# Moving one odd-layer gate tile earlier, reordering the even-layer conv tiles, retiming the x0 spills and first-head work, and issuing several reloads from gpsimd

A Trainium2 kernel in Tile, reviewed for correctness before it was run.

## The reference

~~~python
import math
import jax, jax.numpy as jnp
from jax import lax
import numpy as np
D_MODEL = 2048
BATCH = 1
SEQ = 128
DEPTH = 2
DEC_BATCH = 1
DEC_SEQ = 512
PAST_LEN = 256
GRID_W = 64
HEAD_DIM = 128
Q_BLOCK = 128
WINDOW = 128
ROPE_THETA = 10000.0
EPS = 1e-6
NEG_INF = -1e30
N_EVEN = (DEPTH + 1) // 2
N_ODD = DEPTH // 2
MIX_W = D_MODEL
HALF_W = MIX_W // 2
A_HEADS = HALF_W // HEAD_DIM
A_KV = A_HEADS // 4
A_GROUP = A_HEADS // A_KV
A_W = A_HEADS * HEAD_DIM
A_KV_W = A_KV * HEAD_DIM
B_W = HALF_W
C_HEADS = HALF_W // (2 * HEAD_DIM)
C_V_DIM = 2 * HEAD_DIM
C_QK_W = 2 * C_HEADS * HEAD_DIM
C_W = C_HEADS * C_V_DIM
D_HEADS = HALF_W // HEAD_DIM
D_KV = D_HEADS // 4
D_GROUP = D_HEADS // D_KV
D_W = D_HEADS * HEAD_DIM
D_KV_W = D_KV * HEAD_DIM
EVEN_SPLIT = (A_W, A_KV_W, A_KV_W, A_W, B_W, B_W, B_W, B_W)
ODD_SPLIT = (C_QK_W, C_QK_W, C_W, C_W, D_W, D_KV_W, D_KV_W, D_W)
EVEN_IN = sum(EVEN_SPLIT)
ODD_IN = sum(ODD_SPLIT)
kernel_name = 'hybrid_diffusion_prefix_trunk_step'
def rms_norm(x, g):
    xf = x.astype(jnp.float32)
    y = xf * lax.rsqrt(jnp.mean(xf * xf, axis=-1, keepdims=True) + EPS)
    return y.astype(x.dtype) * g
def modulation(cond, w, b):
    m = jax.nn.silu(cond) @ w + b
    if m.ndim == 2:
        m = m[:, None, :]
    return jnp.split(m, 3, axis=-1)
def split_cols(p, sizes):
    idx = [int(s) for s in np.cumsum(sizes)[:-1]]
    return jnp.split(p, idx, axis=-1)
def axial_rope_tables(n_tokens):
    rows = n_tokens // GRID_W
    row = jnp.repeat(jnp.arange(rows), GRID_W)
    col = jnp.tile(jnp.arange(GRID_W), rows)
    n_freq = HEAD_DIM // 4
    inv = ROPE_THETA ** (-jnp.arange(n_freq, dtype=jnp.float32) / n_freq)
    ang = jnp.stack([row[:, None] * inv, col[:, None] * inv], axis=1)
    return jnp.cos(ang), jnp.sin(ang)
def apply_rope(x, cos, sin):
    shp = x.shape
    xr = x.reshape(shp[:-1] + (2, 2, HEAD_DIM // 4))
    x1, x2 = xr[..., 0, :], xr[..., 1, :]
    c = cos.astype(x.dtype)
    s = sin.astype(x.dtype)
    out = jnp.stack([x1 * c - x2 * s, x1 * s + x2 * c], axis=-2)
    return out.reshape(shp)
def q_heads(x, n_kv, group):
    b, t, _ = x.shape
    return x.reshape(b, t, n_kv, group, HEAD_DIM).transpose(0, 2, 3, 1, 4)
def kv_heads(x, n_kv):
    b, t, _ = x.shape
    return x.reshape(b, t, n_kv, HEAD_DIM).transpose(0, 2, 1, 3)
def merge_heads(o):
    b, k, g, t, d = o.shape
    return o.transpose(0, 3, 1, 2, 4).reshape(b, t, k * g * d)
def softmax_with_sink(s, sink):
    sk = jnp.broadcast_to(sink, s.shape[:-1] + (1,))
    return jax.nn.softmax(jnp.concatenate([sk, s], axis=-1), axis=-1)[..., 1:]
def attend(q, k, v, sink=None):
    b, nk, g, t, d = q.shape
    nb = t // Q_BLOCK
    qb = jnp.moveaxis(q.reshape(b, nk, g, nb, Q_BLOCK, d), 3, 0)
    scale = d ** -0.5
    def one_block(qi):
        s = jnp.einsum('bkgqd,bksd->bkgqs', qi, k).astype(jnp.float32) * scale
        if sink is None:
            p = jax.nn.softmax(s, axis=-1)
        else:
            p = softmax_with_sink(s, sink.astype(jnp.float32)[None, :, :, None, None])
        return jnp.einsum('bkgqs,bksv->bkgqv', p.astype(v.dtype), v)
    o = lax.map(one_block, qb)
    return jnp.moveaxis(o, 0, 3).reshape(b, nk, g, t, v.shape[-1])
def band_blocks(x, nb):
    b, nk, t, d = x.shape
    xp = jnp.pad(x, ((0, 0), (0, 0), (WINDOW, WINDOW), (0, 0))).reshape(b, nk, nb + 2, WINDOW, d)
    return jnp.concatenate([xp[:, :, :-2], xp[:, :, 1:-1], xp[:, :, 2:]], axis=3)
def banded_attend(q, k, v, k_ctx, v_ctx, sink):
    b, nk, g, t, d = q.shape
    nb = t // WINDOW
    qb = q.reshape(b, nk, g, nb, WINDOW, d)
    kb = band_blocks(k, nb)
    vb = band_blocks(v, nb)
    scale = d ** -0.5
    s_ctx = jnp.einsum('bkgnqd,bksd->bkgnqs', qb, k_ctx).astype(jnp.float32) * scale
    s_band = jnp.einsum('bkgnqd,bknsd->bkgnqs', qb, kb).astype(jnp.float32) * scale
    blk = jnp.arange(nb)[:, None, None]
    qpos = blk * WINDOW + jnp.arange(WINDOW)[None, :, None]
    kpos = (blk - 1) * WINDOW + jnp.arange(3 * WINDOW)[None, None, :]
    valid = (jnp.abs(kpos - qpos) <= WINDOW) & (kpos >= 0) & (kpos < t)
    s_band = jnp.where(valid, s_band, NEG_INF)
    n_ctx = k_ctx.shape[2]
    p = softmax_with_sink(jnp.concatenate([s_ctx, s_band], axis=-1),
                          sink.astype(jnp.float32)[None, :, :, None, None, None]).astype(v.dtype)
    o = (jnp.einsum('bkgnqs,bksv->bkgnqv', p[..., :n_ctx], v_ctx)
         + jnp.einsum('bkgnqs,bknsv->bkgnqv', p[..., n_ctx:], vb))
    return o.reshape(b, nk, g, t, d)
def gated_short_conv(u, gate_b, gate_c, w):
    z = gate_c * u
    zp = jnp.pad(z, ((0, 0), (1, 1), (0, 0)))
    conv = zp[:, :-2] * w[0] + zp[:, 1:-1] * w[1] + zp[:, 2:] * w[2]
    return gate_b * conv
def even_mixer(h, w_in, w_out, qn, kn, sink, conv_w, ctx=None, rope=None):
    qa, ka, va, ga, ub, bb, cb, gb = split_cols(h @ w_in, EVEN_SPLIT)
    q = rms_norm(q_heads(qa, A_KV, A_GROUP), qn)
    k = rms_norm(kv_heads(ka, A_KV), kn)
    v = kv_heads(va, A_KV)
    sink_g = sink.reshape(A_KV, A_GROUP)
    if ctx is None:
        o = attend(q, k, v, sink_g)
        new = (k, v)
    else:
        cos, sin = rope
        o = banded_attend(apply_rope(q, cos, sin), apply_rope(k, cos, sin), v, ctx[0], ctx[1], sink_g)
        new = None
    y_a = merge_heads(o) * jax.nn.silu(ga)
    y_b = gated_short_conv(ub, bb, cb, conv_w) * jax.nn.silu(gb)
    return jnp.concatenate([y_a, y_b], axis=-1) @ w_out, new
def odd_mixer(h, w_in, w_out, cqn, ckn, c_lam, c_on, dqn, dkn, lam_init, ctx=None, rope=None):
    cq, ck, cv, cg, dq, dk, dv, dg = split_cols(h @ w_in, ODD_SPLIT)
    b, t, _ = h.shape
    cq = rms_norm(cq.reshape(b, t, 2, C_HEADS, HEAD_DIM).transpose(0, 2, 3, 1, 4), cqn)
    ck = rms_norm(ck.reshape(b, t, 2, C_HEADS, HEAD_DIM).transpose(0, 2, 3, 1, 4), ckn)
    cv = cv.reshape(b, t, C_HEADS, C_V_DIM).transpose(0, 2, 1, 3)
    q_d = rms_norm(q_heads(dq, D_KV, D_GROUP), dqn)
    k_d = rms_norm(kv_heads(dk, D_KV), dkn)
    v_d = kv_heads(dv, D_KV)
    if ctx is None:
        ck_all, cv_all, dk_all, dv_all = ck, cv, k_d, v_d
        new = (ck, cv, k_d, v_d)
    else:
        cos, sin = rope
        cq = apply_rope(cq, cos, sin)
        q_d = apply_rope(q_d, cos, sin)
        ck_all = jnp.concatenate([ctx[0], apply_rope(ck, cos, sin)], axis=3)
        cv_all = jnp.concatenate([ctx[1], cv], axis=2)
        dk_all = jnp.concatenate([ctx[2], apply_rope(k_d, cos, sin)], axis=2)
        dv_all = jnp.concatenate([ctx[3], v_d], axis=2)
        new = None
    lf = c_lam.astype(jnp.float32)
    lam = jnp.exp(jnp.sum(lf[0] * lf[1])) - jnp.exp(jnp.sum(lf[2] * lf[3])) + lam_init
    o1 = attend(cq[:, 0][:, :, None], ck_all[:, 0], cv_all)[:, :, 0]
    o2 = attend(cq[:, 1][:, :, None], ck_all[:, 1], cv_all)[:, :, 0]
    o_c = rms_norm(o1 - lam.astype(o1.dtype) * o2, c_on) * (1.0 - lam_init)
    y_c = o_c.transpose(0, 2, 1, 3).reshape(b, t, C_W) * jax.nn.silu(cg)
    y_d = merge_heads(attend(q_d, dk_all, dv_all)) * jax.nn.silu(dg)
    return jnp.concatenate([y_c, y_d], axis=-1) @ w_out, new
def setup_inputs(seed: int = 0) -> dict:
    key = jax.random.key(seed)
    ks = jax.random.split(key, 32)
    def nrm(k, shape, scale):
        return jax.random.normal(k, shape, jnp.float32) * scale
    def gain(k, shape):
        return 1.0 + nrm(k, shape, 0.05)
    return {
        'x_prompt': nrm(ks[0], (BATCH, SEQ, D_MODEL), 1.0),
        'x_sample': nrm(ks[1], (DEC_BATCH, DEC_SEQ, D_MODEL), 1.0),
        'cache_a_k': nrm(ks[2], (DEC_BATCH, N_EVEN, A_KV, PAST_LEN, HEAD_DIM), 1.0),
        'cache_a_v': nrm(ks[3], (DEC_BATCH, N_EVEN, A_KV, PAST_LEN, HEAD_DIM), 1.0),
        'cache_c_k': nrm(ks[4], (DEC_BATCH, N_ODD, 2, C_HEADS, PAST_LEN, HEAD_DIM), 1.0),
        'cache_c_v': nrm(ks[5], (DEC_BATCH, N_ODD, C_HEADS, PAST_LEN, C_V_DIM), 1.0),
        'cache_d_k': nrm(ks[6], (DEC_BATCH, N_ODD, D_KV, PAST_LEN, HEAD_DIM), 1.0),
        'cache_d_v': nrm(ks[7], (DEC_BATCH, N_ODD, D_KV, PAST_LEN, HEAD_DIM), 1.0),
        'c': nrm(ks[8], (DEC_BATCH, D_MODEL), 1.0),
        'c_ctx': nrm(ks[9], (D_MODEL,), 1.0),
        'norm_g': gain(ks[10], (DEPTH, D_MODEL)),
        'ada_w': nrm(ks[11], (DEPTH, D_MODEL, 3 * D_MODEL), 0.5 * D_MODEL ** -0.5),
        'ada_b': nrm(ks[12], (DEPTH, 3 * D_MODEL), 0.01),
        'ev_w_in': nrm(ks[13], (N_EVEN, D_MODEL, EVEN_IN), D_MODEL ** -0.5),
        'ev_w_out': nrm(ks[14], (N_EVEN, MIX_W, D_MODEL), MIX_W ** -0.5),
        'a_q_norm': gain(ks[15], (N_EVEN, HEAD_DIM)),
        'a_k_norm': gain(ks[16], (N_EVEN, HEAD_DIM)),
        'a_sink': nrm(ks[17], (N_EVEN, A_HEADS), 0.5),
        'b_conv': nrm(ks[18], (N_EVEN, 3, B_W), 0.5),
        'od_w_in': nrm(ks[19], (N_ODD, D_MODEL, ODD_IN), D_MODEL ** -0.5),
        'od_w_out': nrm(ks[20], (N_ODD, MIX_W, D_MODEL), MIX_W ** -0.5),
        'c_q_norm': gain(ks[21], (N_ODD, HEAD_DIM)),
        'c_k_norm': gain(ks[22], (N_ODD, HEAD_DIM)),
        'c_lambda': nrm(ks[23], (N_ODD, 4, HEAD_DIM), 0.1),
        'c_out_norm': gain(ks[24], (N_ODD, C_V_DIM)),
        'd_q_norm': gain(ks[25], (N_ODD, HEAD_DIM)),
        'd_k_norm': gain(ks[26], (N_ODD, HEAD_DIM)),
    }
def reference(x_prompt, x_sample, cache_a_k, cache_a_v, cache_c_k, cache_c_v, cache_d_k, cache_d_v,
              c, c_ctx, norm_g, ada_w, ada_b, ev_w_in, ev_w_out, a_q_norm, a_k_norm, a_sink, b_conv,
              od_w_in, od_w_out, c_q_norm, c_k_norm, c_lambda, c_out_norm, d_q_norm, d_k_norm):
    rope = axial_rope_tables(x_sample.shape[1])
    xp, xs = x_prompt, x_sample
    a_k, a_v, c_k, c_v, d_k, d_v = [], [], [], [], [], []
    for layer in range(DEPTH):
        sh_p, sc_p, gt_p = modulation(c_ctx, ada_w[layer], ada_b[layer])
        sh_s, sc_s, gt_s = modulation(c, ada_w[layer], ada_b[layer])
        hp = rms_norm(xp, norm_g[layer]) * (1.0 + sc_p) + sh_p
        hs = rms_norm(xs, norm_g[layer]) * (1.0 + sc_s) + sh_s
        i = layer // 2
        if layer % 2 == 0:
            w = (ev_w_in[i], ev_w_out[i], a_q_norm[i], a_k_norm[i], a_sink[i], b_conv[i])
            out_p, (kc, vc) = even_mixer(hp, *w)
            out_s, _ = even_mixer(hs, *w, ctx=(cache_a_k[:, i], cache_a_v[:, i]), rope=rope)
            a_k.append(kc)
            a_v.append(vc)
        else:
            lam_init = 0.8 - 0.6 * math.exp(-0.3 * layer)
            w = (od_w_in[i], od_w_out[i], c_q_norm[i], c_k_norm[i], c_lambda[i], c_out_norm[i],
                 d_q_norm[i], d_k_norm[i], lam_init)
            out_p, (ckc, cvc, dkc, dvc) = odd_mixer(hp, *w)
            out_s, _ = odd_mixer(hs, *w, ctx=(cache_c_k[:, i], cache_c_v[:, i], cache_d_k[:, i], cache_d_v[:, i]),
                                 rope=rope)
            c_k.append(ckc)
            c_v.append(cvc)
            d_k.append(dkc)
            d_v.append(dvc)
        xp = xp + gt_p * out_p
        xs = xs + gt_s * out_s
    return (xp, xs, jnp.stack(a_k, axis=1), jnp.stack(a_v, axis=1), jnp.stack(c_k, axis=1),
            jnp.stack(c_v, axis=1), jnp.stack(d_k, axis=1), jnp.stack(d_v, axis=1))
_drawn_inputs = setup_inputs
def setup_inputs(seed=0):
    import zlib
    import numpy as np
    out = dict(_drawn_inputs(seed))
    spreads = {}
    factors = {'cache_a_k': 8.0,
     'cache_a_v': 7.487,
     'cache_c_k': 3.386,
     'cache_c_v': 2.824,
     'cache_d_k': 8.0,
     'cache_d_v': 8.0,
     'ada_b': 3.876,
     'a_q_norm': 8.0,
     'a_sink': 64.0,
     'c_q_norm': 8.0,
     'c_out_norm': 8.0,
     'd_q_norm': 8.0}
    for name, (base, spread) in spreads.items():
        noise = np.random.default_rng([zlib.crc32(name.encode()), seed]).standard_normal(out[name].shape)
        drawn = base * np.exp(spread * noise) if base else spread * noise
        out[name] = __import__('jax').numpy.asarray(drawn.astype(out[name].dtype))
    for name, factor in factors.items():
        out[name] = (out[name] * factor).astype(out[name].dtype)
    return out
~~~

## The kernel before

This version passed the check below.

Parts that the change does not touch are left out, as marked.

~~~python
import math
from contextlib import ExitStack
import ml_dtypes
import numpy as np
import concourse.bass as bass
import concourse.tile as tile
from concourse import mybir
from concourse._compat import with_exitstack
F32 = mybir.dt.float32
F32R = mybir.dt.float32r
BF16 = mybir.dt.bfloat16
AF = mybir.ActivationFunctionType
ALU = mybir.AluOpType
AX = mybir.AxisListType
PSUM = bass.MemoryType.PSUM
DRAM = bass.MemoryType.DRAM
P = 128
D = 2048
KT = D // P
NS = 512
NP = 128
NT = NS + NP
HALF = NT // 2
CTX = 256
EPS = 1e-6
DONE = object()
LAM_INIT = 0.8 - 0.6 * math.exp(-0.3 * 1)
SCALE = P ** -0.5
SPLIT = slice(NS, NT)
EV = {n: o for n, o in zip(("q", "k", "v", "g", "u", "b", "c", "h"),
                           (0, 1024, 1280, 1536, 2560, 3584, 4608, 5632))}
OD = {n: o for n, o in zip(("cq", "ck", "cv", "cg", "dq", "dk", "dv", "dg"),
                           (0, 1024, 2048, 3072, 4096, 5120, 5376, 5632))}
P_BUFS = 4
W_BUFS = 4
TRANS = [0, 1, 4, 5, 6, 7]
GRACE = 3
RAW_AHEAD = 5
SPLIT_AHEAD = 3
FILL0 = 1.68
@with_exitstack
def trunk_kernel(ctx: ExitStack, tc: tile.TileContext, I: dict, O: dict):
    nc = tc.nc
    V, A, PE, G = nc.vector, nc.scalar, nc.tensor, nc.gpsimd
    const = ctx.enter_context(tc.tile_pool(name="const", bufs=1))
    hpool = ctx.enter_context(tc.tile_pool(name="h", bufs=1))
    wpool = ctx.enter_context(tc.tile_pool(name="w", bufs=W_BUFS))
    small = ctx.enter_context(tc.tile_pool(name="small", bufs=4))
    dram = ctx.enter_context(tc.tile_pool(name="scratch", bufs=1, space=DRAM))
    pproj = ctx.enter_context(tc.tile_pool(name="pproj", bufs=1, space=PSUM))
    pS = ctx.enter_context(tc.tile_pool(name="pS", bufs=1, space=PSUM))
    pT = ctx.enter_context(tc.tile_pool(name="pT", bufs=2, space=PSUM))
    def psT():
        return pT.tile([P, 512], F32, tag="T", name="T")
# ... lines 55 to 57 left out
    def open_pool(name):
        pools[name] = tc.tile_pool(name=name, bufs=1, reuse_waits="tile")
# ... lines 60 to 62 left out
    SIZE = {"xr": (NT, 3), "w8": (KT // 2 * P, 4), "sx": (KT // 2 * P, 1), "sf": (KT // 2 * P, 1)}
    def lay_out(tags):
        for tag in tags.split():
            n, bufs = SIZE.get(tag, (6 * HALF, 1))
            pools["cur"].tile([P, n], F32, tag=tag, name=tag, bufs=bufs)
    ident = const.tile([P, P], F32, name="ident")
    half = const.tile([P, 8], F32, name="half")
    V.memset(half, -0.5)
    sT = const.tile([P, KT, 32], F32, name="sT")
    V.memset(sT, 0.0)
    vec = const.tile([P, 160], F32, name="vec")
    open_pool("start")
    sp = pre = pools["cur"]
    rows_a = wpool.tile([P, P], F32, tag="raw", name="rows_a")
    def x_load(b):
        src = I["x_sample"][0, b * P:(b + 1) * P, :] if b < 4 else I["x_prompt"][0]
        ts = []
        for g in range(2):
            ts.append(hpool.tile([P, 1024], F32, tag=f"h{15 - 2 * b - g}", name="xb"))
# ... lines 82 to 89 left out
    rows_b = wpool.tile([P, P], F32, tag="raw", name="rows_b")
# ... lines 91 to 95 left out
    ada_t = [pre.tile([P, 2048], F32, name=f"ada{i}") for i in range(4)]
    ada_sb = pre.tile([P, 512], F32, name="ada_sb")
    h_t = [pre.tile([P, NT], F32, name=f"ht{i}") for i in range(2)]
    th = wpool.tile([32, P], F32, tag="raw", name="th")
# ... lines 100 to 111 left out
    ones = const.tile([P, 32], F32, name="ones")
    V.memset(ones, 1.0)
    mod = [const.tile([P, 48, 2], F32, name=f"mod{l}") for l in range(2)]
    gsc = [const.tile([P, KT, 2], F32, name=f"gsc{l}") for l in range(2)]
    hgt = [const.tile([P, KT, 2], F32, name=f"hgt{l}") for l in range(2)]
    nhgt = [const.tile([P, KT, 2], F32, name=f"nhgt{l}") for l in range(2)]
# ... lines 118 to 133 left out
    def ada_on_pe(l, cb, h=0, n=4):
# ... lines 135 to 149 left out
        red = small.tile([P, n, 2], F32, tag="red", name="red", bufs=2)
# ... lines 151 to 154 left out
    def ada_on_dve(blocks):
        for l, cb in blocks:
            ap = pools["ada"]
            acc = [ap.tile([P, 1024], F32, tag=f"acc{c}", name=f"acc{c}", bufs=1) for c in range(2)]
            for kt in range(KT):
                w = ap.tile([P, 1024], F32, tag="adaw", name="adaw", bufs=3)
# ... lines 161 to 168 left out
            for b in range(2):
# ... lines 170 to 174 left out
                sb = ap.tile([P, 256], F32, tag="sb", name="ada_sb2", bufs=1)
# ... lines 176 to 188 left out
    def new_h(k):
        t = hpool.tile([P, 2, NT], F32R, tag=f"h{k}", name=f"h{k}")
        hs[k], ht[k] = (t[:, 0, :], t[:, 1, :]), t
        return hs[k]
    def load_raw(w_ap, col, qd, js=(0, 4)):
        raw = wpool.tile([P, js[1] - js[0], P], F32, tag="raw", name="raw")
# ... lines 195 to 198 left out
    def split_w(raw):
        wh = wpool.tile(raw.shape, F32R, tag="wh", name="wh")
        wl = wpool.tile(raw.shape, F32R, tag="wl", name="wl")
# ... lines 202 to 204 left out
    HV = ((0, slice(0, HALF)), (1, slice(HALF, NT)))
    last_mm = [None]
    def proj_q(pp, part, qd, pos, halves=HV, alone=False, js=(0, 4)):
        wh, wl = part
        for half_i, sl in halves:
# ... lines 210 to 217 left out
    FIFTHS = (7, 13, 19, 26, 32)
# ... lines 219 to 230 left out
    def new_pp(i):
        if i == 2:
            t = pS.tile([P, 1024], F32, tag="S", name="Sp")
            return t[:, 0:512], t[:, 512:1024]
        return tuple(pproj.tile([P, 512], F32, tag=f"p{h}{i}", name=f"p{h}") for h in "ab")
# ... lines 236 to 261 left out
    def run_tiles(jobs, w_ap, make_h, fill=None, rate=0.0, ahead=None, order=(0, 1, 2, 3), before=None,
                  last=None, by_half=False, mid=False, trans=[], grace=0, cut=None, summed=None, led=None, freed=None,
                  n_lead=3):
        if trans:
            lp = tc.tile_pool(name="lead", bufs=1, side="right")
            lead_pool = lp.__enter__()
            sums = {n: lead_pool.tile([P, NT], F32, name=f"sum{n}") for n in trans}
# ... lines 269 to 379 left out
    def run_pairs(cols, w_ap, mov, room, begin, out, tail):
        ap = pools["cur"]
        W8 = KT // 2
        def load8(tag, col, k0, bufs):
            t = ap.tile([P, W8, P], F32, tag=tag, name=tag, bufs=bufs)
# ... lines 385 to 397 left out
        def operand(p, name):
# ... lines 399 to 401 left out
            if name == "N5":
                x = st8["x"] = ap.tile([P, W8, P], F32, tag="sx", name="sx", bufs=1)
# ... lines 404 to 406 left out
            if name == "P6":
                V.tensor_add(st8["x"], st8["x"], a("A11"))
                f = st8["f"] = ap.tile([P, W8, P], F32, tag="sf", name="sf", bufs=1)
# ... lines 410 to 419 left out
        MOV = {"Q1": "B11", "N5": "T1", "P6": "T2", "Q2": "B21", "P7": "T3", "Q3": "B22", "P4": "T4"}
        BANK = {"N5": "pb0", "Q3": "pb0", "Q2": "pb1"}
# ... lines 422 to 451 left out
        for i, (p, name) in enumerate(seq):
            bank, rows_, new = BANK.get(name, f"pa{(p + 1) % 2}"), mov[MOV[name]], name in ("Q1", "N5", "Q2")
            if new:
                banks[bank] = pproj.tile([P, 512], F32, tag=bank, name="pq")[:, 0:HALF]
# ... lines 456 to 478 left out
    def stage(ap, pp):
        s = ap.tile([P, NT], F32, tag="stg", name="stg", bufs=2)
        for i, sl in HV:
            A.copy(s[:, sl], pp[i][:, 0:HALF])
        return s
# ... lines 484 to 490 left out
    def gate(ap, pp, dst):
        t = ap.tile([P, NT], F32, tag="stg", name="gt_t", bufs=2)
        for i, sl in HV:
            A.activation(t[:, sl], pp[i][:, 0:HALF], AF.Tanh, scale=0.5)
            V.scalar_tensor_tensor(out=dst[:, sl], in0=t[:, sl], scalar=1.0, in1=pp[i][:, 0:HALF],
                                   op0=ALU.add, op1=ALU.mult)
    def k_gen(ap, pp, tag, src, gain, new_out, then=None, more=0, places=None):
        def place(c, b, name):
            if places is None:
                return ap.tile([P, b, P], F32, tag="rp", name=name, bufs=3)
            return places[:, c:c + b, :]
        raw = ap.tile([P, 2, P], F32, tag="ctxk", name="ctxk", bufs=1)
        nc.sync.dma_start(raw, src.rearrange("(c p) d -> p c d", p=P))
        x = stage(ap, pp) if places is None else pp
        yield
        ss = small.tile([P, 5], F32, tag="ss", name="ss")
        kg = place(0, 5, "kg")
        junk = ap.tile([P, P], F32, tag="junk", name="junk", bufs=1)
# ... lines 509 to 517 left out
        r = small.tile([P, 5], F32, tag="r", name="r")
        V.tensor_scalar(ss, ss, 1.0 / P, EPS, ALU.mult, ALU.add)
        G.tensor_tensor(r, ss, half[:, 0:5], op=ALU.pow)
        V.tensor_mul(kg, kg, r[:, :, None].to_broadcast([P, 5, P]))
        nc.gpsimd.dma_start(new_out, kg[:, 4, :])
        m1, m2 = place(5, 4, "m1"), place(9, 4, "m2")
        x = kg[:, 0:4, :].rearrange("p b (a h f) -> p (b a) h f", a=2, h=2)
# ... lines 525 to 530 left out
        V.tensor_add(m1, m1, m2)
        for _ in range(2 + more):
            yield
        release(tag)
        hi, lo = (ap.tile([P, 896], F32R, tag=tag + t, name=tag + t) for t in "hl")
# ... lines 536 to 546 left out
    def q_gen(ap, pp, tag, gain, then=None, wait=True):
        x = ap.tile([P, NT], F32, tag="stg", name="qx", bufs=2)
        sq = ap.tile([P, NT], F32, tag="stg", name="qsq", bufs=2)
        for i, sl in HV:
            A.activation(x[:, sl], pp[i][:, 0:HALF], AF.Copy, scale=gain)
            A.activation(sq[:, sl], pp[i][:, 0:HALF], AF.Square)
        sw = ap.tile([P, NS], F32, tag="rp", name="qsw", bufs=3)
# ... lines 554 to 556 left out
        m = ap.tile([P, NS], F32, tag="rp", name="qm", bufs=3)
        V.tensor_mul(m, x[:, 0:NS], cosT)
        V.tensor_add(m, m, sw)
        yield
        ss = psT()
        for g, o in enumerate((0, 256, 384)):
            PE.matmul(ss[32 * g:32 * g + 32, 0:256], ones, sq[:, o:o + 256], start=True, stop=True,
                      tile_position=(0, 32 * g))
        sb = ap.tile([96, 256], F32, tag="qs", name="qs", bufs=1)
        A.copy(sb, ss[0:96, 0:256])
        if wait:
            yield
        t = psT()
        for j in range(2):
            PE.transpose(t[:, j * 96:(j + 1) * 96], sb[:, j * P:(j + 1) * P], ident[0:96, 0:96])
        u = small.tile([P, 6], F32, tag="ss", name="u")
# ... lines 573 to 575 left out
        r6 = small.tile([P, 6], F32, tag="r" + tag, name="r" + tag, bufs=1)
        G.tensor_tensor(r6, u, half[:, 0:6], op=ALU.pow)
        r = [r6[:, c:c + 1] for c in (0, 3, 1, 4, 5)]
        hi, lo = (ap.tile([P, NT], F32R, tag=tag + t, name=tag + t) for t in "hl")
# ... lines 580 to 584 left out
    def ctx_load(ap, src, w):
        raw = ap.tile([P, 2, w], F32, tag="ctxv", name="ctxv", bufs=1)
        nc.sync.dma_start(raw, src.rearrange("(c p) d -> p c d", p=P))
        return raw
    def v_rows(ap, x, hi, lo, cols, new_out):
# ... lines 590 to 592 left out
        vp = ap.tile([P, P], F32, tag="vp", name="vp", bufs=1)
        V.tensor_copy(vp, t)
        split(hi[:, 6, cols], lo[:, 6, cols], vp)
        nc.gpsimd.dma_start(new_out, vp)
    def v_tiles(ap, w):
        release("v")
        st["v"] = tuple(ap.tile([P, 7, w], F32R, tag=t, name=t) for t in ("vh", "vl"))
        return st["v"]
    def v_gen(ap, pp, src, new_out):
        x = stage(ap, pp)
        yield
        hi, lo = v_tiles(ap, P)
        split(hi[:, 0:2, :], lo[:, 0:2, :], ctx_load(ap, src, P))
        v_rows(ap, x, hi, lo, slice(0, P), new_out)
    def v_load(i):
        t = pools["cur"].tile([P, NT], F32, tag="vraw", name="vraw", bufs=1)
        nc.sync.dma_start(t, vdram[i])
        return t
    def v_kept(ap, first, raw, idx, new_out, then):
# ... lines 612 to 615 left out
        for j in range(len(idx)):
            cols = slice(j * P, (j + 1) * P)
            v_rows(ap, x, hi, lo, cols, new_out[:, cols])
            if j + 1 < len(idx):
                x = v_load(idx[j + 1])
                yield
        attn.append(then())
    def soft(ap, width, s, n, rsc, nsink=None, sink=None):
        nm = small.tile([P, 1], F32, tag="nm", name="nm")
# ... lines 625 to 629 left out
        p = ap.tile([P, width], F32, tag="P", name="p", bufs=P_BUFS)
        l = small.tile([P, 1], F32, tag="l", name="l")
        A.activation(p[:, 0:n], s, AF.Exp, scale=rsc, bias=nm, accum_out=l)
        if sink is not None:
            es = small.tile([P, 1], F32, tag="es", name="es")
            A.activation(es, sink, AF.Exp, bias=nm)
            V.tensor_add(l, l, es)
        rl = small.tile([P, 1], F32, tag="rl", name="rl")
        V.reciprocal(rl, l)
        return p, rl, l
    def pt_group(ap, pieces):
# ... lines 641 to 644 left out
        hi = ap.tile([P, 512], F32R, tag="pth", name="pth", bufs=2)
        lo = ap.tile([P, 512], F32R, tag="ptl", name="ptl", bufs=2)
        split(hi[:, 0:n], lo[:, 0:n], t[:, 0:n])
        return hi, lo
    def scores(q, blk, k, segs, masks=()):
        s = pS.tile([P, 1024], F32, tag="S", name="S")
# ... lines 651 to 660 left out
    PROMPT_SEGS = [(0, CTX + NS - P, 2 * P)]
    DENSE_SEGS = [(128, 0, 384), (512, 384, 384)]
# ... lines 663 to 676 left out
    def pair_gen(ap, width, k, v, qs, banded, emit, done, sinks):
# ... lines 678 to 705 left out
        for u in range(6):
# ... lines 707 to 710 left out
            if u >= 1:
                groups(u - 1, [0, 2])
            yield
            if u < 5:
                score(u, 1)
# ... lines 716 to 718 left out
            if u < 5:
                yield
        done()
    CS = ((0, slice(0, HALF), slice(0, HALF), 0),
          (1, slice(HALF, NS), slice(0, NS - HALF), 0),
          (1, slice(NS, NT), slice(NS - HALF, HALF), 1))
    TOKS = ((slice(0, NS), 0), (SPLIT, 1))
    band = const.tile([P, 3, P], BF16, name="band")
    mask_lo, mask_hi, identb = (band[:, i, :] for i in range(3))
    tables = const.tile([P, 1536], F32, name="tables")
    cosR, sinR = (tables[:, o:o + 256].rearrange("p (b f) -> p b f", f=32) for o in (0, 256))
    cosT, sinT = tables[:, 512:1024], tables[:, 1024:1536]
    gain_rows = const.tile([P, 3, P], F32, name="gain_rows")
    gains = {n: vec[:, 154 + i:155 + i] for i, n in enumerate(("a_q_norm", "c_q_norm", "d_q_norm"))}
    gains.update({n: gain_rows[:, i, :] for i, n in enumerate(("a_k_norm", "c_k_norm", "d_k_norm"))})
    sink = const.tile([P, 8], F32, name="sink")
    nsink = const.tile([P, 8], F32, name="nsink")
    nlam = const.tile([P, 1], F32, name="nlam")
    fill0 = ada_on_dve([(0, 8), (0, 10), (1, 4), (1, 0), (1, 6), (1, 2), (1, 8), (1, 10)])
    ydram = [dram.tile([P, NT], F32, name=f"yd{k}") for k in range(KT)]
    x0dram = [dram.tile([P, 4 * NT + 1], F32, name=f"x0d{g}") for g in range(4)]
    xdram = [dram.tile([P, NT], F32, name=f"xd{k}") for k in range(KT)]
    vdram = [dram.tile([P, NT], F32, name=f"vd{k}") for k in range(10)]
    rdram = [dram.tile([P, NT], F32, name=f"rd{k}") for k in range(4)]
    hdram = [dram.tile([P, 2, HALF], F32R, name=f"hd{k}") for k in range(8)]
    y = [None] * KT
    st = {}
    def save_y(*ks):
        for k in ks:
            nc.gpsimd.dma_start(ydram[k], y[k])
    def y_maker(tags, width, held=()):
        def make(k):
            if k in held:
                drain(attn)
                t = y[k]
            else:
                t = pools["cur"].tile([P, width], F32, tag=tags[k % len(tags)], name="yin", bufs=4 // len(tags))[:, 0:NT]
                nc.sync.dma_start(t, ydram[k])
            hi, lo = new_h(k)
            split(hi, lo, t)
        return make
    xTm = [sp.tile([P, 4 * NT + 1], F32, name=f"xT{g}") for g in range(4)]
    xT = [t[:, 0:4 * NT].rearrange("p (j t) -> p j t", j=4) for t in xTm]
    rx = sp.tile([P, 5], F32, name="rx")
    rows = tables[:, 0:NT]
    def x_block(b, ts):
        s4 = small.tile([P, 2], F32, tag="s4", name="s4")
        for g in range(4):
# ... lines 767 to 772 left out
            if g % 2 == 0:
                junk = pS.tile([P, 1024], F32, tag="S", name="sqj")
                A.activation(junk, ts[g // 2], AF.Square, accum_out=s4[:, g // 2:g // 2 + 1])
        ss = small.tile([P, 1], F32, tag="nm", name="ssx")
# ... lines 777 to 784 left out
    def ada_group(g, js):
        for cb in (4 + g, g):
            ada_on_pe(0, cb, js[0] // 2, js[1] - js[0])
        if g == 3 and js[1] == 4:
            for i, n in enumerate(("a_k_norm", "c_k_norm", "d_k_norm")):
                load_rows(gain_rows[:, i, :], n)
            nc.sync.dma_start(band, I["k_band"])
            load_rows(sink, "a_sink")
    for b in range(5):
# ... lines 794 to 798 left out
    def h0_maker(k):
# ... lines 800 to 807 left out
            V.scalar_tensor_tensor(out=lo[:, sl], in0=t[:, sl], scalar=mod[0][:, k, c:c + 1], in1=hi[:, sl],
                                   op0=ALU.add, op1=ALU.subtract)
        if k == KT - 1:
            nc.sync.dma_start(tables, I["k_tables"])
            V.tensor_scalar(nsink, sink, -1.0, None, ALU.mult)
    def keep(ui, n, pp):
        g = {(6, 0): 0, (6, 4): 1, (7, 0): 2, (7, 4): 3}.get((ui, n))
        if g is not None:
            V.tensor_copy(xTm[g][:, 4 * NT:], pp[1][:, 0:1])
            nc.gpsimd.dma_start(x0dram[g], xTm[g])
    def even_start():
        close("start")
        open_pool("even")
    def ada_start():
        pools["ada_"] = tc.tile_pool(name="ada", bufs=1, side="right")
        pools["ada"] = pools["ada_"].__enter__()
    def k_job(tag, src, gain, new_out, *a):
        return lambda pp: k_gen(pools["cur"], pp, tag, src, gains[gain], new_out, *a)
    def v_job(src, new_out, *a):
        return lambda pp: v_gen(pools["cur"], pp, src, new_out, *a)
    def q_job(tag, gain, then=None):
        return lambda pp: q_gen(pools["cur"], pp, tag, gains[gain], then)
    def y_pair(i, bufs=2):
        t = pools["cur"].tile([P, 2, NT], F32, tag="y", name="y", bufs=bufs)
# ... lines 832 to 834 left out
    def gate_job(i):
        def f(pp):
            if i - i % 2 not in gated:
                gated[i - i % 2] = y_pair(i - i % 2)
            gate(pools["cur"], pp, y[i])
        return f
    def pair_then(width, kk, i, gated):
        def then():
# ... lines 843 to 852 left out
            sinks = [(nsink[:, j:j + 1], sink[:, j:j + 1]) for j in (i, i + 1)]
            return Task(pair_gen(pools["cur"], width, st[kk], st["v"], (st["q0"], st["q1"]), True, emit, done, sinks),
                        kk, "v", "q0", "q1")
        return then
    def late_gate_job(i, load=False):
        def f(pp):
            ap = pools["cur"]
            if load:
                y[i] = ap.tile([P, NT], F32, tag="vraw", name="yl", bufs=1)
                nc.sync.dma_start(y[i], ydram[i])
            elif i < 8:
                drain(attn)
            t = ap.tile([P, NT], F32, tag="stg", name="gt_t", bufs=2)
            g = ap.tile([P, NT], F32, tag="rp", name="gg", bufs=3)
            for j, sl in HV:
                A.activation(t[:, sl], pp[j][:, 0:HALF], AF.Tanh, scale=0.5)
                V.scalar_tensor_tensor(out=g[:, sl], in0=t[:, sl], scalar=1.0, in1=pp[j][:, 0:HALF],
# ... lines 870 to 873 left out
    def u_job(pp):
        st["u"] = stage(pools["cur"], pp)
    def c_job(i):
        def f(pp):
            ap = pools["cur"]
            z = ap.tile([P, 644], F32, tag="z", name="z", bufs=1)
            for c in (0, 513, 514, 643):
# ... lines 881 to 885 left out
            t = ap.tile([P, 642], F32, tag="rp", name="cv", bufs=3)
# ... lines 887 to 892 left out
    def b_job(i):
# ... lines 894 to 900 left out
        return f
    jobs = []
    def b_tiles(i):
        for n, fn in (("u", u_job), ("c", c_job(i)), ("b", b_job(i)), ("h", late_gate_job(8 + i))):
            jobs.append((EV[n] + i * P, fn))
    for i in range(4):
        kv, h = i // 2, 2 * i
        if i % 2 == 0:
            jobs.append((EV["k"] + kv * P, k_job("k0", I["cache_a_k"][0, 0, kv], "a_k_norm", O["new_a_k"][0, 0, kv],
                                                         None, 1)))
            jobs.append((EV["v"] + kv * P, v_job(I["cache_a_v"][0, 0, kv], O["new_a_v"][0, 0, kv])))
        jobs.append((EV["q"] + h * P, q_job("q0", "a_q_norm")))
        jobs.append((EV["q"] + (h + 1) * P, q_job("q1", "a_q_norm", pair_then(640, "k0", h, gated))))
        b_tiles(i)
        for j in (h, h + 1):
            jobs.append((EV["g"] + j * P, late_gate_job(j) if i else gate_job(j)))
    for i in range(4, 8):
        b_tiles(i)
    u0, c0, b0, h0, g0, g1 = jobs[4:10]
    jobs[0:10] = [u0, c0, jobs[0], jobs[1], g0, jobs[2], jobs[3], g1, b0, h0]
    run_tiles(jobs, I["ev_w_in"][0], h0_maker, fill0, FILL0, ada_group, trans=TRANS, grace=GRACE, cut=((0, 2), (2, 4)),
              summed=keep, led=even_start, freed=ada_start)
    drain(prep)
# ... lines 924 to 926 left out
    N_SINGLE = (4, 4)
    room = [tables[:, i * HALF:(i + 1) * HALF] for i in range(4)]
    W_OUT = [I["ev_w_out"][0], I["od_w_out"][0]]
    T, t1 = [], []
    HX = (1, 0)
    def big(tag, shape=(P, NT), dtype=F32, bufs=1):
        n = 6 * HALF if tag[0] == "T" else 8 * P
        return pools["cur"].tile([P, n], dtype, tag=tag, name=tag, bufs=bufs)
# ... lines 935 to 944 left out
    def forms():
        f = None
        def load(j):
            ts = [big("w8", bufs=4)[:, 0:NT] for _ in range(2)]
            for i in range(2):
                nc.sync.dma_start(ts[i], ydram[j + 8 * i])
            return ts
        T.clear()
        t1.clear()
        nxt = load(0)
        for j in range(8):
            (ya, yb), nxt = nxt, (load(j + 1) if j < 7 else None)
            b11, b12, b21, b22 = (t[:, HV[h][1]] for t in (ya, yb) for h in HX)
            x = big("sx")[:, 0:3 * HALF]
            if f is None:
                f = big("sf")
            d = room[j] if j < 4 else f[:, (j - 4) * HALF:(j - 3) * HALF] if j < 7 else b11
            make_form(x, d, b11, b12, b21, b22, big(f"T{j}", dtype=F32R))
            yield
    def res_load(l, n):
        st["xr", n] = pools["cur"].tile([P, NT], F32, tag="xr", name="xr", bufs=3)
        nc.sync.dma_start(st["xr", n], xdram[n] if l else x0dram[n // 4][:, n % 4 * NT:(n % 4 + 1) * NT])
    def res_sum(l, n, src, cs, g=None):
        xr = st["xr", n]
        for i, dsl, ssl, c in cs:
            V.scalar_tensor_tensor(out=xr[:, dsl], in0=src[:, ssl], scalar=(g or hgt)[l][:, n, c:c + 1],
                                   in1=xr[:, dsl], op0=ALU.mult, op1=ALU.add)
    def late_yin(k):
        t = pools["cur"].tile([P, NT], F32, tag="xr", name="yin", bufs=3)
        nc.sync.dma_start(t, ydram[k])
        split(*new_h(k), t)
    def half_of(k0, i):
        sl = HV[HX[i]][1]
        return lambda j: (hs[k0 + j][0][:, sl], hs[k0 + j][1][:, sl])
    def form_of(i):
        return lambda j: (T[j][:, 0, i * HALF:(i + 1) * HALF], T[j][:, 1, i * HALF:(i + 1) * HALF])
    def project(w, cols, n0, maker, job, begin, out, tail, by_half=False):
        go_on = run_tiles([(cols[n], job(n)) for n in range(3)], w, maker, order=(0, 2, 1, 3), by_half=by_half)
        quarters = [(cols[n], qd) for n in range(3, n0) for qd in range(4)]
        raws, parts = [], []
        def run_ahead(t):
            while len(raws) < min(t + 4, len(quarters)):
                raws.append(load_raw(w, *quarters[len(raws)]))
            while len(parts) < min(t + SPLIT_AHEAD, len(quarters)):
                parts.append(split_w(raws[len(parts)]))
        run_ahead(0)
        go_on()
        for n in range(3, n0):
            pp, t = new_pp((n - 3) % 2), 4 * (n - 3)
            for hv in ([HV] if n < n0 - 1 else [[HV[HX[1]]], [HV[HX[0]]]]):
                for qd in range(4):
                    proj_q(pp, parts[t + qd], qd, qd, hv)
# ... lines 997 to 1014 left out
    def project_out(l, maker, finish, last, tail):
        n0 = N_SINGLE[l]
        def job(n):
            def f(pp):
# ... lines 1019 to 1021 left out
                for _ in range(1 + 2 * l):
                    yield
                finish(n)
            return f
        def later(n):
            for _ in range(1 + l):
                yield
            finish(n)
        def begin(p):
# ... lines 1031 to 1045 left out
    def mid_tile(n):
        return pools["cur"].tile([P, NT], F32, tag=n, name=n, bufs=1)
# ... lines 1048 to 1063 left out
    def x1_done(n):
        nc.gpsimd.dma_start(xdram[n], st["xr", n])
        squares(n)
    def x1_last(t, h):
        n, sl = KT - 2 + t, HV[h][1]
        if t != h:
            squares(n, sl)
            return
        nc.gpsimd.dma_start(xdram[n], st["xr", n])
        if h:
            g = norm_half(n, h)
# ... lines 1075 to 1080 left out
    def norm_half(n, h):
        sl = HV[h][1]
        A.activation(st["sq"][:, sl], st["xr", n][:, sl], AF.Square)
        yield
        starts = [HALF * h, HALF * h + P, HALF * (h + 1) - P]
        tot = psT()
        ss = small.tile([P, 3], F32, tag="ss", name="ss1")
        r = small.tile([P, 3], F32, tag="r", name="r1")
# ... lines 1089 to 1096 left out
        for _ in range(1 + h):
            yield
        rt = psT()
        with tc.issue_after(last_mm[0].ins) if h else ExitStack():
# ... lines 1101 to 1110 left out
    def x1_back(k, t, i=0):
        x1[k] = t[:, i * NT:(i + 1) * NT]
        nc.sync.dma_start(x1[k], xdram[k])
    project_out(0, y0_maker, x1_done, x1_last, x1_tail)
    made = set()
    def h1_maker(k, hv):
# ... lines 1117 to 1137 left out
        if len(hv) == 2 or hv[0][0] == 1:
            if k < 8:
                nc.gpsimd.dma_start(hdram[k], ht[k][:, :, HV[HX[1]][1]])
            made.add(k)
        if k == KT - 1 and hv[-1][0] == 1:
            attn.append(forms1())
    def forms1():
        T.clear()
        t1.clear()
        for j, tag in enumerate((3, 4, 5, 6, 7, 1, 2, 0)):
            while j + 8 not in made:
                yield
            for k in (j, j + 8):
                for sl, c in TOKS:
                    A.activation(x1[k][:, sl], x1[k][:, sl], AF.Identity, bias=mod[1][:, k, c:c + 1])
            b11, b12, b21, b22 = (x1[k][:, HV[h][1]] for k in (j, j + 8) for h in HX)
            x = big("sx")[:, 0:3 * HALF]
            if j in (4, 6):
                st["d"] = mid_tile("sq" if j == 4 else "acc")
            d = room[j] if j < 4 else st["d"][:, j % 2 * HALF:(j % 2 + 1) * HALF]
            make_form(x, d, b11, b12, b21, b22, big(f"T{tag}", dtype=F32R))
            yield
    FRONT = [("g", i) for i in range(10, 16)] + [t for a, b in ((6, 0), (0, 2), (2, 4))
                                                for t in (("v", a), ("v", a + 1), ("g", b), ("g", b + 1))] + \
        [("r", i) for i in range(4)] + [("v", i) for i in (4, 5, 8, 9)]
    N_FRONT = 6
    FIRST = [OD[n] + (m * 4 + 3) * P for n in ("cq", "ck") for m in range(2)]
    def front_col(kind, i):
        if kind == "r":
            return FIRST[i]
        return (OD["cv"] + i * P if i < 8 else OD["dv"] + (i - 8) * P) if kind == "v" else \
            (OD["cg"] + i * P if i < 8 else OD["dg"] + (i - 8) * P)
    def kept(n):
        st["kept", n] = pools["cur"].tile([P, NT], F32, tag="xr", name="kept", bufs=3)
    def keep_tile(n):
        kind, i = FRONT[n]
        nc.gpsimd.dma_start({"v": vdram, "g": ydram, "r": rdram}[kind][i], st["kept", n])
    def gate_of(dst, src, sign=1):
        A.activation(dst, src, AF.Tanh, scale=0.5)
        V.scalar_tensor_tensor(out=dst, in0=dst, scalar=1.0, in1=src, op0=ALU.add if sign > 0 else ALU.subtract,
                               op1=ALU.mult)
    def front_job(n):
        def f(pp):
            kept(n)
            for i, sl in HV:
                gate_of(st["kept", n][:, sl], pp[i][:, 0:HALF])
            keep_tile(n)
        return f
# ... lines 1186 to 1189 left out
    def front_out(p, t, c, a, b):
        n = N_FRONT + 2 * p + t
        dst = st["kept", n][:, HV[HX[c]][1]]
        if FRONT[n][0] == "g":
            if b is not None:
                V.tensor_add(b, a, b)
            gate_of(dst, a if b is None else b, -1 if t else 1)
        elif b is None:
            A.activation(dst, a, AF.Copy, scale=-1.0)
# ... lines 1199 to 1205 left out
    def front_tail(name):
        if name == "P7":
            for j in range(8):
                nc.gpsimd.dma_start(ht[j][:, :, HV[HX[1]][1]], hdram[j])
    project(I["od_w_in"][0], [front_col(*t) for t in FRONT], N_FRONT, h1_maker, front_job, front_begin, front_out,
            front_tail, by_half=True)
    nc.gpsimd.dma_start(tables, I["k_tables"])
    close("mid")
    open_pool("odd")
    def odd_start():
        ap = pools["cur"]
        lam4 = ap.tile([P, 4, P], F32, tag="rp", name="lam4", bufs=3)
        nc.sync.dma_start(lam4, I["c_lambda"][0].rearrange("a d -> (a d)").partition_broadcast(P)
                          .rearrange("p (a d) -> p a d", a=4))
        lp = ap.tile([P, 2, P], F32, tag="rp", name="lp", bufs=3)
        V.tensor_mul(lp, lam4[:, 0:4:2, :], lam4[:, 1:4:2, :])
        ls = small.tile([P, 2], F32, tag="ls", name="ls", bufs=1)
        V.tensor_reduce(ls, lp, axis=AX.X, op=ALU.add)
        le = small.tile([P, 2], F32, tag="le", name="le", bufs=1)
# ... lines 1225 to 1227 left out
        con = ap.tile([P, 2 * P], F32, name="con")
        st["con"] = con
        nc.sync.dma_start(con, I["c_out_norm"][0].partition_broadcast(P))
        V.tensor_scalar(con, con, 1.0 - LAM_INIT, None, ALU.mult)
    def gated_y(i, late=False):
        t = y_pair(i, 1)
        if not late:
            for k in (i, i + 1):
                nc.sync.dma_start(y[k], ydram[k])
        return t
    def diff_gen(ap, h, v, ks, qs, late):
# ... lines 1239 to 1241 left out
        def score(u, m):
# ... lines 1243 to 1251 left out
            w = small.tile([P, 1], F32, tag="w", name="w")
# ... lines 1253 to 1260 left out
        def weigh(u):
# ... lines 1262 to 1269 left out
            on = ap.tile([P, 256], F32, tag="on", name="on", bufs=2)
            A.activation(on, o, AF.Copy, scale=rls[u])
            ssq = small.tile([P, 1], F32, tag="ssq", name="ssq")
            junk = ap.tile([P, 256], F32, tag="junk2", name="junk2")
            A.activation(junk, on, AF.Square, accum_out=ssq)
            V.tensor_scalar(ssq, ssq, 1.0 / 256, EPS, ALU.mult, ALU.add)
            rn = small.tile([P, 1], F32, tag="rn", name="rn")
# ... lines 1277 to 1288 left out
        for u in range(7):
            if u < 5:
                score(u, 0)
            if 1 <= u < 6:
                groups(u - 1)
            yield
            if u >= 2:
                out(u - 2)
# ... lines 1297 to 1300 left out
            if u < 6:
                yield
        save_y(2 * h, 2 * h + 1)
    def v_then(w, src, idx, new_out, then):
        def load(pp=None):
            st["vfirst"] = v_load(idx[0]), ctx_load(pools["cur"], src, w)
        def gen():
            return v_kept(pools["cur"], *st["vfirst"], idx, new_out, then)
        return load, gen
    def diff_then(n, h):
        def then():
            q = "ab"[n % 2]
            return Task(diff_gen(pools["cur"], h, st["v"], (st["k0"], st["k1"]), (st["q0" + q], st["q1" + q]), n == 0),
                        "k0", "k1", "v", "q0" + q, "q1" + q)
        return then
    def dense_then(n):
        def then():
            q, k, i = "ab"[n % 2], f"k{n // 2}", 8 + 2 * n
            def gen():
                t = gated_y(i, n == 0)
                def emit(blk, o):
# ... lines 1322 to 1324 left out
                    else:
                        V.tensor_mul(d, o, d)
                yield from pair_gen(pools["cur"], 768, *args, False, emit, lambda: save_y(i, i + 1), [(), ()])
            args = st[k], st["v"], (st["q0" + q], st["q1" + q])
            return Task(gen(), k, "v", "q0" + q, "q1" + q)
        return then
    def with_load(load, job):
        def f(pp):
            load()
            return job(pp)
        return f
    jobs = []
    heads = (3, 0, 1, 2)
    def k_args(m, h):
# ... lines 1339 to 1341 left out
        return v_then(256, I["cache_c_v"][0, 0, h], (2 * h, 2 * h + 1), O["new_c_v"][0, 0, h], diff_then(n, h))
    def first_head():
        ap = pools["cur"]
        raws = []
        for i in (2, 0, 3, 1):
            raws.append(ap.tile([P, 768], F32, tag="P", name="first", bufs=P_BUFS)[:, 0:NT])
            nc.sync.dma_start(raws[-1], rdram[i])
        load, vgen = c_then(0)
        load()
        k0, q0, k1, q1 = raws
        def queries():
            for m, x in enumerate((q0, q1)):
                yield from q_gen(ap, (x[:, 0:HALF], x[:, HALF:NT]), f"q{m}a", gains["c_q_norm"])
        def keys():
            for m, x in enumerate((k0, k1)):
                tag, src, gain, new_out = k_args(m, heads[0])
                yield from k_gen(ap, x, tag, src, gains[gain], new_out,
                                 places=ap.tile([P, 14, P], F32, tag="vh", name="kpl"))
            yield from vgen()
        early.extend([keys(), queries()])
        advance(early, 2)
    for n in range(1, 4):
        h = heads[n]
        load, vgen = c_then(n)
        for m in range(2):
            jobs.append((OD["cq"] + (m * 4 + h) * P, q_job(f"q{m}" + "ab"[n % 2], "c_q_norm")))
        for m in range(2):
            job = k_job(*k_args(m, h), *((vgen, 0) if m else (None, 1)))
            jobs.append((OD["ck"] + (m * 4 + h) * P, job if m else with_load(load, job)))
    for n in range(4):
        kv, q = n // 2, "ab"[n % 2]
        jobs.append((OD["dq"] + 2 * n * P, q_job("q0" + q, "d_q_norm")))
        jobs.append((OD["dq"] + (2 * n + 1) * P, q_job("q1" + q, "d_q_norm", dense_then(n) if n % 2 else None)))
        if n % 2 == 0:
            load, vgen = v_then(P, I["cache_d_v"][0, 0, kv], (8 + kv,), O["new_d_v"][0, 0, kv], dense_then(n))
            jobs.append((OD["dk"] + kv * P, with_load(load, k_job(f"k{kv}", I["cache_d_k"][0, 0, kv], "d_k_norm",
                                                                  O["new_d_k"][0, 0, kv], vgen))))
    for i in (6, 7, 8, 9):
        jobs.append((front_col("g", i), late_gate_job(i, True)))
    odd_start()
    first_head()
    run_tiles(jobs, I["od_w_in"][0], None, mid=True, n_lead=0)
    drain(prep)
    advance(attn, 1)
    def y1_maker(k):
        if k == 4:
# ... lines 1388 to 1390 left out
            lay_out("T7 T6 xr T5 w8 sx sf T4")
            attn.append(forms())
        if k % 8 >= 4:
            late_yin(k)
        else:
            t = pools["cur"].tile([P, 768], F32, tag="P", name="yin", bufs=P_BUFS)[:, 0:NT]
            nc.sync.dma_start(t, ydram[k])
            split(*new_h(k), t)
    def rows_out(n):
        xr = st["xr", n]
        ot = pools["cur"].tile([P, 5, P], F32, tag="ot", name="ot", bufs=2)
        A.copy(ot[:, 0:4, :], to_rows(cols_of(xr), True).rearrange("p (b f) -> p b f", b=4))
        A.copy(ot[:, 4, :], to_rows(cols_of(xr), False))
        nc.gpsimd.dma_start(O["y_sample"][0, :, n * P:(n + 1) * P].rearrange("(b p) d -> p b d", p=P), ot[:, 0:4, :])
        nc.gpsimd.dma_start(O["y_prompt"][0, :, n * P:(n + 1) * P], ot[:, 4, :])
    def rows_later(n):
        yield
        rows_out(n)
    def rows_last(t, h):
# ... lines 1410 to 1414 left out
        if h == 0:
            st["ot"] = pools["cur"].tile([P, 5, P], F32, tag="ot", name="ot", bufs=2)
# ... lines 1417 to 1419 left out
        A.copy(ot[:, bs[0]:bs[0] + 2, :], tr[:, 0:2 * P].rearrange("p (b f) -> p b f", b=2))
        nc.sync.dma_start(O["y_sample"][0, bs[0] * P:(bs[0] + 2) * P, n * P:(n + 1) * P]
                          .rearrange("(b p) d -> p b d", p=P), ot[:, bs[0]:bs[0] + 2, :])
        if h:
# ... lines 1424 to 1427 left out
_INS = ["x_prompt", "x_sample", "cache_a_k", "cache_a_v", "cache_c_k", "cache_c_v", "cache_d_k", "cache_d_v",
        "c", "c_ctx", "norm_g", "ada_w", "ada_b", "ev_w_in", "ev_w_out", "a_q_norm", "a_k_norm", "a_sink",
        "b_conv", "od_w_in", "od_w_out", "c_q_norm", "c_k_norm", "c_lambda", "c_out_norm", "d_q_norm", "d_k_norm"]
_OUTS = {"y_prompt": (1, 128, 2048), "y_sample": (1, 512, 2048),
# ... lines 1432 to 1448 left out
def kernel(**inputs):
    import concourse.bacc as _bacc
    from concourse.bass_utils import run_bass_kernel_spmd as _run
    nc = _bacc.Bacc("TRN2", target_bir_lowering=False, num_devices=1, dynamic_dma_scratch_size=8192)
    arrays, I, O = {}, {}, {}
    data = {n: np.ascontiguousarray(inputs[n]) for n in _INS}
    data.update(_shape_constants())
    for name, a in data.items():
        arrays[f"in_{name}"] = a
        I[name] = nc.dram_tensor(f"in_{name}", a.shape, mybir.dt.from_np(a.dtype), kind="ExternalInput").ap()
    for name, shape in _OUTS.items():
        O[name] = nc.dram_tensor(f"out_{name}", shape, F32, kind="ExternalOutput").ap()
# ... lines 1461 to 1465 left out
~~~

## The change

The change rebalances work across the two layers of the trunk without altering the mathematics. In the even layer, the conv tiles run one group earlier relative to the attention pairs, and the four `x0dram` spills move to the last lead unit. In the odd layer, the projection for gate 8 moves from the tail to the third job, where `gate_job1` parks the gate in `ydram[8]`. The first head's queries and keys start two steps later, and reloads of `ydram` and `rdram` go out on the gpsimd queue.

~~~diff
--- before.py
+++ after.py
@@ -752,9 +752,9 @@
                 drain(attn)
                 t = y[k]
             else:
                 t = pools["cur"].tile([P, width], F32, tag=tags[k % len(tags)], name="yin", bufs=4 // len(tags))[:, 0:NT]
-                nc.sync.dma_start(t, ydram[k])
+                nc.gpsimd.dma_start(t, ydram[k])
             hi, lo = new_h(k)
             split(hi, lo, t)
         return make
     xTm = [sp.tile([P, 4 * NT + 1], F32, name=f"xT{g}") for g in range(4)]
@@ -810,9 +810,9 @@
         if k == KT - 1:
             nc.sync.dma_start(tables, I["k_tables"])
             V.tensor_scalar(nsink, sink, -1.0, None, ALU.mult)
     def keep(ui, n, pp):
-        g = {(6, 0): 0, (6, 4): 1, (7, 0): 2, (7, 4): 3}.get((ui, n))
+        g = {(7, 0): 0, (7, 5): 1, (7, 6): 2, (7, 7): 3}.get((ui, n))
         if g is not None:
             V.tensor_copy(xTm[g][:, 4 * NT:], pp[1][:, 0:1])
             nc.gpsimd.dma_start(x0dram[g], xTm[g])
     def even_start():
@@ -910,12 +910,17 @@
                                                          None, 1)))
             jobs.append((EV["v"] + kv * P, v_job(I["cache_a_v"][0, 0, kv], O["new_a_v"][0, 0, kv])))
         jobs.append((EV["q"] + h * P, q_job("q0", "a_q_norm")))
         jobs.append((EV["q"] + (h + 1) * P, q_job("q1", "a_q_norm", pair_then(640, "k0", h, gated))))
-        b_tiles(i)
+        if i == 0:
+            b_tiles(0)
+        else:
+            b_tiles(i + 1)
         for j in (h, h + 1):
             jobs.append((EV["g"] + j * P, late_gate_job(j) if i else gate_job(j)))
-    for i in range(4, 8):
+        if i == 0:
+            b_tiles(1)
+    for i in range(5, 8):
         b_tiles(i)
     u0, c0, b0, h0, g0, g1 = jobs[4:10]
     jobs[0:10] = [u0, c0, jobs[0], jobs[1], g0, jobs[2], jobs[3], g1, b0, h0]
     run_tiles(jobs, I["ev_w_in"][0], h0_maker, fill0, FILL0, ada_group, trans=TRANS, grace=GRACE, cut=((0, 2), (2, 4)),
@@ -970,9 +975,9 @@
             V.scalar_tensor_tensor(out=xr[:, dsl], in0=src[:, ssl], scalar=(g or hgt)[l][:, n, c:c + 1],
                                    in1=xr[:, dsl], op0=ALU.mult, op1=ALU.add)
     def late_yin(k):
         t = pools["cur"].tile([P, NT], F32, tag="xr", name="yin", bufs=3)
-        nc.sync.dma_start(t, ydram[k])
+        nc.gpsimd.dma_start(t, ydram[k])
         split(*new_h(k), t)
     def half_of(k0, i):
         sl = HV[HX[i]][1]
         return lambda j: (hs[k0 + j][0][:, sl], hs[k0 + j][1][:, sl])
@@ -1327,8 +1332,15 @@
                 yield from pair_gen(pools["cur"], 768, *args, False, emit, lambda: save_y(i, i + 1), [(), ()])
             args = st[k], st["v"], (st["q0" + q], st["q1" + q])
             return Task(gen(), k, "v", "q0" + q, "q1" + q)
         return then
+    def gate_job1(i):
+        def f(pp):
+            g = pools["cur"].tile([P, NT], F32, tag="rp", name="gg", bufs=3)
+            for j, sl in HV:
+                gate_of(g[:, sl], pp[j][:, 0:HALF])
+            nc.gpsimd.dma_start(ydram[i], g)
+        return f
     def with_load(load, job):
         def f(pp):
             load()
             return job(pp)
@@ -1344,20 +1356,22 @@
         ap = pools["cur"]
         raws = []
         for i in (2, 0, 3, 1):
             raws.append(ap.tile([P, 768], F32, tag="P", name="first", bufs=P_BUFS)[:, 0:NT])
-            nc.sync.dma_start(raws[-1], rdram[i])
+            nc.gpsimd.dma_start(raws[-1], rdram[i])
         load, vgen = c_then(0)
         load()
         k0, q0, k1, q1 = raws
         def queries():
+            yield from [None] * 2
             for m, x in enumerate((q0, q1)):
                 yield from q_gen(ap, (x[:, 0:HALF], x[:, HALF:NT]), f"q{m}a", gains["c_q_norm"])
         def keys():
+            yield from [None] * 2
             for m, x in enumerate((k0, k1)):
                 tag, src, gain, new_out = k_args(m, heads[0])
                 yield from k_gen(ap, x, tag, src, gains[gain], new_out,
-                                 places=ap.tile([P, 14, P], F32, tag="vh", name="kpl"))
+                                 more=1, places=ap.tile([P, 14, P], F32, tag="vh", name="kpl"))
             yield from vgen()
         early.extend([keys(), queries()])
         advance(early, 2)
     for n in range(1, 4):
@@ -1375,10 +1389,11 @@
         if n % 2 == 0:
             load, vgen = v_then(P, I["cache_d_v"][0, 0, kv], (8 + kv,), O["new_d_v"][0, 0, kv], dense_then(n))
             jobs.append((OD["dk"] + kv * P, with_load(load, k_job(f"k{kv}", I["cache_d_k"][0, 0, kv], "d_k_norm",
                                                                   O["new_d_k"][0, 0, kv], vgen))))
-    for i in (6, 7, 8, 9):
+    for i in (6, 7, 9):
         jobs.append((front_col("g", i), late_gate_job(i, True)))
+    jobs.insert(2, (front_col("g", 8), gate_job1(8)))
     odd_start()
     first_head()
     run_tiles(jobs, I["od_w_in"][0], None, mid=True, n_lead=0)
     drain(prep)
@@ -1393,9 +1408,9 @@
         if k % 8 >= 4:
             late_yin(k)
         else:
             t = pools["cur"].tile([P, 768], F32, tag="P", name="yin", bufs=P_BUFS)[:, 0:NT]
-            nc.sync.dma_start(t, ydram[k])
+            nc.gpsimd.dma_start(t, ydram[k])
             split(*new_h(k), t)
     def rows_out(n):
         xr = st["xr", n]
         ot = pools["cur"].tile([P, 5, P], F32, tag="ot", name="ot", bufs=2)
~~~

## The check

The check is the build for the chip, then a run in the instruction-level simulator with its race detector on. The run must end, and the outputs must be finite and agree with the reference within bounds. The ways it can end:

A. it passes
B. a data race: two accesses to the same memory (SBUF, PSUM or DRAM) that nothing orders, a PSUM bank conflict among them
C. a semaphore race: a wait that different increments can meet, or an increment or clear that is not ordered with a wait and can change what the wait sees
D. deadlock or hang: instructions wait on each other for ever, whether the build finds the cycle, the simulator stops, or the run times out
E. NaN or inf turns up in an output or on the way
F. wrong values: finite, but they differ from the reference by more than the check allows
G. a read of memory that was never written or still holds another tile's data, or an access out of bounds
H. the build refuses the kernel: no space, an operand or instruction that the hardware rules do not allow, or a check of the builder such as low-precision accumulation
I. the chip stops the program with an error

## The review, before the run

**Gate 8 of the odd layer (least trusted).** In the old version, gates 6, 7, 8 and 9 were late. `FRONT` makes gates 10 to 15 and 0 to 5 and stores them in `ydram`. The tail jobs `late_gate_job(i, True)` load the finished attention tile from `ydram[i]`, multiply it by the gate and store it again.

The consumer side matches this. `dense_then(0)` has `i = 8` and calls `gated_y(i, n == 0)`. With `late` true, nothing is loaded into `y[8]` or `y[9]`. The elided head of `emit` must therefore write `o` into the unwritten tile, and only the `else` branch runs `V.tensor_mul(d, o, d)`. The task ends with `save_y(i, i + 1)`.

The new order for block 8 is:
- Job 2, `gate_job1(8)`, computes `(tanh(g/2)+1)*g` and runs `nc.gpsimd.dma_start(ydram[i], g)`.
- Much later, `dense_then(0)` allocates the pair without loading `ydram[8]` and fills it with raw attention.
- `save_y(8, 9)` overwrites `ydram[8]`, so the stored gate is gone and was never read.
- The tail loop is now `(6, 7, 9)`, so nothing multiplies block 8 by a gate.
- `y1_maker(8)` and `forms()` read the ungated tile.

No hunk touches `gated_y`, `dense_then` or its `emit`. The hunk offsets add up (+5 before line 1327, +12 by 1344), so no edit is hidden between them. The elided branch cannot already multiply by a loaded gate. Before the change, `ydram[8]` still held the even layer's mixer output at that point, and the gate was applied once, by the tail job.

**Size of the error.** One of 16 contraction blocks enters as `o` instead of `2*silu(g)*o`, for all 640 tokens. `cache_d_v` is scaled by 8, so sample-side `o` can be several units. With `w_out` at `2048^-0.5`, 128 bad columns give roughly `sqrt(128/2048)*8 = 2` before the half gate. With a modulation gate of a few tenths, that leaves a few tenths on `y_sample`, whose values are of order one. This is finite and far above rounding. The `new_*` cache outputs do not depend on it.

**DRAM ordering.** `ydram[8]` is written by `gate_job1` and then by `save_y`. These are tracked DRAM tiles, so the two writes are ordered. The lost gate is a logic fault and gives no race. The gpsimd reloads in `y_maker`, `late_yin`, `y1_maker` and `first_head` keep the same tracked dependencies. The shapes are plain 128-row copies with no cast.

**Even job order.** `jobs[4:10]` is still u0, c0, b0, h0, g0, g1, because `b_tiles(0)` comes before the two gates. Conv tiles then come as 1, 2, 3, 4, 5, 6, 7, each once. The first ten jobs, which `TRANS` indexes, are unchanged. u stays directly before c, so `st["u"]` is safe. Four tiles still separate each second query from its late gates.

**`keep`.** The keys become (7,0), (7,5), (7,6), (7,7). All of these tiles are in `TRANS`, and unit 7 was already used by the old table. If one callback never fired, `x0dram[g]` would be read unwritten. The loop is not visible, so a small doubt remains.

**`gate_job1` operands.** `rp` already carries `[P, NT]` tiles. `gate_of` reads one PSUM operand, and Tanh is already in use.

**`first_head` timing.** Two extra yields plus `more=1` delay keys and queries, and one inserted job delays the next `k0`. `rp` has three slots, and `qm` tiles live across two yields, so slot pressure rises somewhat. A build-time slot deadlock is possible but not indicated. PSUM use follows the existing job pattern.

**Late gate 9.** It is still the last job, well after `save_y(8, 9)`.

Chances: A 6, B 2, C 1, D 5, E 1, F 79, G 4, H 2, I 0.

Forecast: F

## The result

The version gave wrong values.

~~~text
output 0 (1, 128, 2048): relative error 3.698e-02 (under 2e-2 is asked for); farthest at (0, 93, 1520): 0.3870019316673279 for 0.951990008354187
output 1 (1, 512, 2048): relative error 2.004e-01 (under 2e-2 is asked for); farthest at (0, 126, 202): -1.71559476852417 for 3.5462512969970703
output 2 (1, 1, 2, 128, 128): relative error 5.552e-07 (under 2e-2 is asked for); farthest at (0, 0, 0, 56, 58): -0.6642767786979675 for -0.6642795205116272
output 3 (1, 1, 2, 128, 128): relative error 5.698e-07 (under 2e-2 is asked for); farthest at (0, 0, 0, 31, 14): 2.215258836746216 for 2.215261936187744
output 4 (1, 1, 2, 4, 128, 128): relative error 6.863e-07 (under 2e-2 is asked for); farthest at (0, 0, 1, 3, 77, 32): 0.0643596425652504 for 0.06436382234096527
output 5 (1, 1, 4, 128, 256): relative error 7.348e-07 (under 2e-2 is asked for); farthest at (0, 0, 3, 86, 163): -0.014101877808570862 for -0.01410675048828125
output 6 (1, 1, 2, 128, 128): relative error 6.699e-07 (under 2e-2 is asked for); farthest at (0, 0, 0, 13, 10): -2.63739275932312 for -2.6373891830444336
output 7 (1, 1, 2, 128, 128): relative error 7.220e-07 (under 2e-2 is asked for); farthest at (0, 0, 1, 41, 110): 0.8434110879898071 for 0.843407154083252
~~~

## Why

**The fault.** The gate of odd-layer block 8 is computed and stored, and then overwritten before anything reads it.

The change takes 8 out of the tail loop, which becomes `for i in (6, 7, 9):`. In its place it adds `jobs.insert(2, (front_col("g", 8), gate_job1(8)))`. The new job forms `(tanh(g/2)+1)*g`, which is `2*silu(g)`, and ends with `nc.gpsimd.dma_start(ydram[i], g)`.

The consumer of block 8 is `dense_then(0)`, where `i` is 8. It still calls `gated_y(i, n == 0)`, so `late` is true. `gated_y` loads only under `if not late:`, so `ydram[8]` is not fetched. The printed branch of `emit` that multiplies, `V.tensor_mul(d, o, d)`, stands under an `else`. The late case takes the other path and writes the bare attention result. At the end of the task, `save_y(i, i + 1)` stores blocks 8 and 9 to `ydram[8]` and `ydram[9]`, over the parked gate.

In the version before, `late_gate_job(8, True)` then loaded that bare result, multiplied it by the gate and stored it again. Nothing does so now. The output projection therefore reads `o` where it should read `2*silu(g)*o`, in one of sixteen contraction blocks.

**How the message follows.** Outputs 4 to 7 are the odd layer's keys and values, which come before the mixer's gates. They agree to about 7e-7. This clears the even layer on the prompt columns, including the conv reorder and the prompt part of the x0 spills. It also clears the retimed first-head keys for the prompt up to the `new_out` store in `k_gen`; the extra `more=1` yield and the split into `hi` and `lo` come after that store.

Only outputs 0 and 1 are wrong, and both lie behind the output projection. The sample error (2.004e-01) is about five times the prompt's (3.698e-02). That suits a D-head block: the sample attends to `cache_d_v`, scaled by 8.0, and the prompt does not. A gate lost on a C-head block would act on the result of `rms_norm(o1 - lam.astype(o1.dtype) * o2, c_on)`, whose scale does not follow the cache's, and would be expected to hurt both outputs about alike. The values stay finite, because `ydram[8]` holds a written, finite attention result when the projection reads it.

**The smallest repair (not run).** Restore `for i in (6, 7, 8, 9):` and drop the `jobs.insert` line. The tail job then gates block 8 as before.

To keep the early gate instead, `gated_y` must load `y[8]` from `ydram[8]` even when `late` is true. `emit` must then multiply for block 8 and go on writing the bare result for block 9 (also not run). Either form should cure the fault, because the gate reaches the product again.

**Lines with nothing to do with it.** The reloads moved from `nc.sync` to `nc.gpsimd`, the extra yields and `more=1` carry the same data. So do the `keep` table and the order of `b_tiles`.

**What is not settled.** The condition in `emit` is left out above. That it does not multiply in the late case is inferred from the old version passing: there, the gate of block 8 was applied in the tail. No run isolates this change from the others. The sample columns of the even layer, the first head's queries, its keys after the `new_out` store, and the odd layer's reloads in `y1_maker` and `late_yin` are therefore cleared only by argument.

## On a chip

A chip would be expected to give wrong `y_prompt` and `y_sample` too, with no error raised by this fault, because the program itself drops one factor and no timing is involved. This rests on the code; nothing was run on a chip.

## The review in hindsight

The review named the cause and the letter. The deciding step was following the new store to its reader: "`dense_then(0)` allocates the pair without loading `ydram[8]` and fills it with raw attention", and then "`save_y(8, 9)` overwrites `ydram[8]`, so the stored gate is gone and was never read."

It also closed the obvious escape. It noted that no hunk touches `gated_y`, `dense_then` or `emit`. The hunk offsets it cited agree with this, though offsets alone would not show an edit that keeps the line count. From the old version's single tail multiply it concluded that the unseen branch of `emit` cannot already apply a gate.

Its size estimate, "a few tenths on `y_sample`", was rough: the farthest element is off by about 5.3, though the relative error is 0.2. The prediction that the `new_*` outputs would be untouched held.

## What to carry to other kernels

When a change moves a producer ahead of its consumer, find the line that now reads the stored value, and check that no later store to the same buffer comes first. A flag such as `late` that told the consumer "the factor comes afterwards" must change together with the schedule. Dependency tracking orders two writes to one DRAM tile perfectly well and says nothing when the first is never read. In the check, it was the comparison of values that caught it.
